# A change to a kernel

A Trainium2 kernel in raw Bass. Each change is traced through the code before it is run; then its result is given, and at the end why.

## The inputs

From the reference program:

~~~python
D_MODEL = 1024
BATCH = 1
SEQ = 512
DEPTH = 2
MIX_WIDTH = D_MODEL
MLA_HEADS = 8
MLA_NOPE_DIM = 64
MLA_ROPE_DIM = 32
MLA_V_DIM = 64
MLA_Q_LORA = 384
MLA_KV_LORA = 256
MLA_WIDTH = MLA_HEADS * MLA_V_DIM
ROPE_THETA = 10000.0
Q_BLOCK = 128
CONV_CH = MIX_WIDTH - MLA_WIDTH
CONV_GROUPS = 8
CONV_K = 31
IN_COLS = MLA_Q_LORA + MLA_KV_LORA + MLA_ROPE_DIM + 2 * CONV_CH
D_FF = 2816
FFN_CONV_K = 3
EPS = 1e-6
N_MIXERS = 2
N_SSD_LAYERS = (DEPTH + 1) // 2
N_HGRN_LAYERS = DEPTH // 2
SSD_EXPAND = 2
SSD_D_INNER = SSD_EXPAND * D_MODEL
SSD_HEAD_DIM = 64
SSD_N_HEADS = SSD_D_INNER // SSD_HEAD_DIM
SSD_N_GROUPS = 4
SSD_HEADS_PER_GROUP = SSD_N_HEADS // SSD_N_GROUPS
SSD_D_STATE = 128
SSD_CONV_WIDTH = 4
SSD_CHUNK = 128
SSD_BC_DIM = SSD_N_GROUPS * SSD_D_STATE
SSD_CONV_DIM = SSD_D_INNER + 2 * SSD_BC_DIM
SSD_IN_DIM = SSD_D_INNER + SSD_CONV_DIM + SSD_N_HEADS
HGRN_EXPAND = 128
HGRN_N_HEADS = D_MODEL // HGRN_EXPAND
HGRN_HEAD_V = D_MODEL // HGRN_N_HEADS
def setup_inputs(seed=0):
    out = dict(first_inputs(seed))
    for name, value in second_inputs(seed + 1).items():
        if name != "x":
            out[name + "_2"] = value
    return out
def setup_inputs(seed=0):
    import zlib
    import numpy as np
    out = dict(_drawn_inputs(seed))
    spreads = {}
    factors = {'g_mix': 8.0,
     'g_q': 8.0,
     'g_kv': 8.0,
     'b_dw_conv': 4.575,
     'g_conv_ln': 8.0,
     'b_conv_ln': 8.0,
     'g_ffn': 4.776,
     'b_dw_ffn': 4.981,
     'g_final': 2.945,
     'ssd_conv_b_2': 6.57,
     'ssd_d_2': 8.0,
     'ssd_norm_w_2': 8.0,
     'hgrn_norm_w_2': 8.0}
    for name, (base, spread) in spreads.items():
        noise = np.random.default_rng([zlib.crc32(name.encode()), seed]).standard_normal(out[name].shape)
        drawn = base * np.exp(spread * noise) if base else spread * noise
        out[name] = __import__('jax').numpy.asarray(drawn.astype(out[name].dtype))
    for name, factor in factors.items():
        out[name] = (out[name] * factor).astype(out[name].dtype)
    return out
~~~

## The kernel

This version passes the check below. Parts that the changes do not touch are left out, as marked.

~~~python
import math
from contextlib import ExitStack
import numpy as np
import concourse.bass as bass
from concourse import mybir
F32 = mybir.dt.float32
F32R = mybir.dt.float32r
I32 = mybir.dt.int32
U8 = mybir.dt.uint8
ALU = mybir.AluOpType
ACT = mybir.ActivationFunctionType
AX = mybir.AxisListType.X
P = 128
S = 512
TT = S // P
D = 1024
KD = D // P
DEPTH = 2
HEADS, NOPE, ROPE, VDIM = 8, 64, 32, 64
QK = NOPE + ROPE
Q_LORA, KV_LORA = 384, 256
KQ, KKV = Q_LORA // P, KV_LORA // P
CONV_CH, CONV_K = 512, 31
CT = CONV_CH // P
# ... lines 25 to 30 left out
BLK = 8 * P
R = 4
# ... lines 33 to 64 left out
C_NW = C_DS + DI // P
C_LG = C_NW + DI // P
C_LB = C_LG + 4 * KD
C_LOW = C_LB + 4 * KD
C_HN = C_LOW + HH
NPRM = C_HN + 1
# ... lines 71 to 82 stand in the diff
LBLK = W_IN + W_KV + W_UQ + W_O + W_UP + W_DN
O_KV = W_IN
O_UQ = O_KV + W_KV
O_WO = O_UQ + W_UQ
O_UP = O_WO + W_O
O_DN = O_UP + W_UP
assert LBLK % R == 0 and O_UP % R == 0 and O_WO % R == 0
NB1 = DEPTH * LBLK
assert NB1 % R == 0
# ... lines 92 to 119 left out
TILES = [(0, "dt")] + [(0, c) for c in CONV_T]
# ... lines 121 to 134 left out
def program(nc, xT, wts, prm_d, pos_d, ident_d, tri_d, lev_d, pT, out):
    es = ExitStack()
    with es:
        def sem(name):
            return es.enter_context(nc.semaphore(name))
        top = [16512]
        def at(name, shape, dt=F32, off=None):
            size = int(np.prod(shape[1:])) * mybir.dt.size(dt)
            if off is None:
                off = top[0]
                top[0] += (size + 31) // 32 * 32
            return nc.alloc_sbuf_tensor_at(name, shape, dt, offset=off), off
        w_raw, _ = at("w_raw", [P, R, BLK])
        w_hi, _ = at("w_hi", [P, R, BLK], F32R)
        w_lo, _ = at("w_lo", [P, R, BLK], F32R)
        xres, _ = at("xres", [P, KD, S])
        x_hi, o_xhi = at("x_hi", [P, KD, S], F32R)
        x_lo, o_xlo = at("x_lo", [P, KD, S], F32R)
        ident, _ = at("ident", [P, P])
        ones, _ = at("ones", [P, P])
        rope_cs, o_rope = at("rope_cs", [P, S])
        rstd, _ = at("rstd", [P, S])
# ... lines 157 to 175 stand in the diff
        p_t, _ = at("p_t", [P, 2, TT, S], F32, o_xlo)
# ... lines 177 to 182 stand in the diff
        kvf, _ = at("kvf", [P, KKV, S], F32, o_uhi)
        cqf, _ = at("cqf", [P, KQ, S], F32, o_uhi + 2 * 2048)
        cq_hi, _ = at("cq_hi", [P, KQ, S], F32R)
        cq_lo, _ = at("cq_lo", [P, KQ, S], F32R)
        kv_hi, _ = at("kv_hi", [P, KKV, S], F32R)
        kv_lo, _ = at("kv_lo", [P, KKV, S], F32R)
        mrow, _ = at("mrow", [P, 2, S], F32R, o_uhi)
        ptmp, _ = at("ptmp", [P, 2, S], F32, o_uhi + 10240)
        q_hi, o_qhi = at("q_hi", [P, 2, S], F32R)
        q_lo, _ = at("q_lo", [P, 2, S], F32R)
        a_sb, _ = at("a_sb", [P, S], F32, o_qhi)
        g_sb, _ = at("g_sb", [P, S], F32, o_qhi + 2048)
        sg_sb, _ = at("sg_sb", [P, S], F32, o_qhi + 4096)
        qf, _ = at("qf", [P, S])
        wtmp, _ = at("wtmp", [P, S], F32, o_yc + 3 * 2048)
        krlo, _ = at("krlo", [P, S], F32R, o_qhi + 6144)
        mixer_end = top[0]
        top[0] = big
        f_hi, _ = at("f_hi", [P, FT, S], F32R)
        f_lo, _ = at("f_lo", [P, FT, S], F32R)
        xn, _ = at("xn", [P, 2, S])
        yz0, _ = at("yz0", [P, 2, S], F32, o_sq)
        yz1, _ = at("yz1", [P, 1, S])
        yz2, _ = at("yz2", [P, 1, S], F32, o_ssum)
        yz = [(yz0[:, 0, :], yz0[:, 1, :]), (yz1[:, 0, :], yz2[:, 0, :])]
        sgz, _ = at("sgz", [P, S], F32, o_root)
        ffn_end = top[0]
        top[0] = big
        y, o_y = at("y", [P, DI // P, S])
        xs, o_work = at("xs", [P, 2, GT, S])
        xdt, _ = at("xdt", [P, TT, GT * P])
        wx, _ = at("wx", [P, TT - 1, GT * P])
        hst, _ = at("hst", [P, TT - 1, GT * P])
        bT, _ = at("bT", [P, S])
        cT, _ = at("cT", [P, 2, S])
        b_l, _ = at("b_l", [P, TT - 1, P])
        cb, _ = at("cb", [P, S])
        seg, _ = at("seg", [P, 2, S])
        ctu, _ = at("ctu", [P, 2, S - P])
        cs, _ = at("cs", [P, S])
        cs_hi, _ = at("cs_hi", [P, S], F32R)
        cs_lo, _ = at("cs_lo", [P, S], F32R)
        csT, _ = at("csT", [P, TT, SH])
        dtT, _ = at("dtT", [P, TT, SH])
        w_t, _ = at("w_t", [P, TT, SH])
        dec, _ = at("dec", [P, TT, SH])
        cend, _ = at("cend", [P, TT, SH], F32, o_y + 4 * 2048)
        ident_r, _ = at("ident_r", [P, SH], F32R)
        aex, _ = at("aex", [P, 1])
        tri, _ = at("tri", [P, P], F32, o_onr)
        ssd_end = top[0]
        dtw = [at(f"dtw{i}", [P, S], F32, o_y + (8 + i) * 2048)[0] for i in range(8)]
        y2_hi, _ = at("y2_hi", [P, 8, S], F32R, o_work)
        y2_lo, _ = at("y2_lo", [P, 8, S], F32R, o_work + 16384)
        top[0] = big
        a_hi, _ = at("a_hi", [P, HF, S], F32R)
        a_lo, _ = at("a_lo", [P, HF, S], F32R)
        rl, _ = at("rl", [P, 2, S])
        sqf, _ = at("sqf", [P, 2, S])
        pf, _ = at("pf", [P, KP, S])
        p_hi, _ = at("p_hi", [P, KP, S], F32R)
        p_lo, _ = at("p_lo", [P, KP, S], F32R)
        sgp, _ = at("sgp", [P, 2, S])
        mlp_end = top[0]
        top[0] = big
        xg_hi, _ = at("xg_hi", [P, KD, S], F32R)
        xg_lo, _ = at("xg_lo", [P, KD, S], F32R)
        o_hi, o_lo = x_hi, x_lo
        qT, _ = at("qT", [P, S])
        sk, _ = at("sk", [P, S])
        kw, _ = at("kw", [P, 2, S])
        qw, _ = at("qw", [P, 2, S])
        fch, _ = at("fch", [P, 2, 2 * S])
        vT, _ = at("vT", [P, S])
        vt, _ = at("vt", [P, TT, P])
        sgh, _ = at("sgh", [P, 2, S])
        dg, _ = at("dg", [P, TT, P])
        offd, _ = at("offd", [P, 2, 384])
        osq, _ = at("osq", [P, S])
        ov, _ = at("ov", [P, S])
        rn, _ = at("rn", [P, S])
        lev, _ = at("lev", [P, DIAG, P], I32)
# ... lines 265 to 267 left out
        ps = [es.enter_context(nc.psum_tensor(f"ps{i}", [P, S], F32)) for i in range(8)]
# ... lines 269 to 277 left out
        x_split = sem("x_split")
        x_sq = sem("x_sq")
        sq_used = sem("sq_used")
        sum_ready = sem("sum_ready")
        stat_ready = sem("stat_ready")
# ... lines 283 to 294 left out
        ot_done, o_round, o_split = sem("ot_done"), sem("o_round"), sem("o_split")
        tap = sem("tap")
        u1_ready, ptap, pconv_done = sem("u1_ready"), sem("ptap"), sem("pconv_done")
        yc_ready, ln_ready, u_ready, u_round, u_split = (sem("yc_ready"), sem("ln_ready"),
                                                                 sem("u_ready"), sem("u_round"), sem("u_split"))
# ... lines 300 to 355 left out
        def _(pool):
            def split(n):
# ... lines 358 to 361 left out
                nc.gpsimd.tensor_scalar(w_hi[:, s, :], w_raw[:, s, :], 1.0, 0.0, ALU.mult, ALU.add).then_inc(w_rounded[s], 1)
# ... lines 363 to 365 left out
            def conv_steps(l):
                c, pc, done = POOL_CH, l * LPC + PL, l * (2 * CONV_K - 2)
                y1 = yconv[:, c, :]
                def scaled(k):
                    w = prm[:, pc + L_CW + c * CONV_K + k, :]
                    if k == 0:
                        pool.wait_ge(u1_ready, l + 1)
                        ins = nc.gpsimd.tensor_scalar(y1, upad[:, c, k:k + S], w, prm[:, pc + L_CB + c, :], ALU.mult, ALU.add)
                    else:
                        if k >= 3:
                            pool.wait_ge(ptap, done + 2 * k - 2)
                        ins = nc.gpsimd.tensor_scalar(ptmp[:, k % 2, :], upad[:, c, k:k + S], w, None, ALU.mult)
                    ins.then_inc(ptap, 1)
                def added(k):
                    pool.wait_ge(ptap, done + 2 * k)
                    nc.gpsimd.tensor_tensor(y1, y1, ptmp[:, k % 2, :],
                                            ALU.add).then_inc(ptap if k < CONV_K - 1 else pconv_done, 1)
                scaled(0)
                scaled(1)
                yield
                for k in range(2, CONV_K):
                    scaled(k)
                    added(k - 1)
                    yield
                added(CONV_K - 1)
                yield
# ... lines 392 to 397 stand in the diff
            for n in range(DEPTH * LBLK, NBLK):
                split(n)
        @block.tensor
        def _(pe):
            def block_in(n):
                s = n[1] % R
                pe.wait_ge(w_split[s], n[0] + (n[1] // R + 1))
                return s
            passed = [R - 1]
            def three(out, whi, wlo, xhi, xlo, first, last):
                mm = nc.tensor.matmul(out, whi, xhi, start=first, stop=False)
                if passed:
                    mm.then_inc(w_used[passed.pop(0)], 1)
                mm = nc.tensor.matmul(out, whi, xlo, start=False, stop=False)
                if passed:
                    mm.then_inc(w_used[passed.pop(0)], 1)
                return nc.tensor.matmul(out, wlo, xhi, start=False, stop=last)
# ... lines 415 to 418 left out
            def stat(out, l, k):
                pe.wait_ge(sum_ready, l * 6 + (k + 1))
                nc.tensor.matmul(out, ones[:, :], ssum[:, :], start=True, stop=True).then_inc(stat_ready, 1)
            def row_stat(out, l, k, extra=None):
                pe.wait_ge(sum_ready, l * 6 + (k + 1))
                for tt in range(TT):
                    c = slice(tt * P, (tt + 1) * P)
                    mm = nc.tensor.matmul(out[:, tt:tt + 1], (root if k <= 0 else ssum)[:, c], ones[:, 0:1], start=True,
                                          stop=extra is None)
                    if extra is not None:
                        mm = nc.tensor.matmul(out[:, tt:tt + 1], root[:, c], ecol[:, extra, :], start=False, stop=True)
                mm.then_inc(stat_ready, 1)
            def row_factor(out, n):
                pe.wait_ge(root_used, n + 2)
                for tt in range(TT):
                    mm = nc.tensor.matmul(out[:, tt * P:(tt + 1) * P], rowm[:, 1, tt:tt + 1].to_broadcast([P, P]), ident[:, :],
                                          start=True, stop=True)
                mm.then_inc(factor_ready, 1)
# ... lines 437 to 440 left out
            with pe.Fori(0, DEPTH) as l:
                lb = l * (LBLK // R)
                entered = {}
                for t, kt in IN_STEPS:
# ... lines 445 to 449 left out
                    if t < 2:
                        pe.wait_ge(x_split, l * 2 * KD + (kt + 1))
# ... lines 452 to 467 left out
                    if t == T_KR:
                        pe.wait_ge(kvn_ready, l * KKV + KKV)
# ... lines 470 to 473 left out
                pe.wait_ge(kv_split, l * KKV + KKV)
# ... lines 475 to 481 left out
                def query(h):
                    bank(0, l * BU[0] + 1)
                    s = block_in((lb, O_UQ + h // 2))
                    for kt in range(KQ):
                        c = (h % 2) * Q_LORA + kt * P
                        mm = three(ps[0][:, :], w_hi[:, s, c:c + P], w_lo[:, s, c:c + P],
                                   cq_hi[:, kt, :], cq_lo[:, kt, :], kt == 0, kt == KQ - 1)
                    mm.then_inc(acc_ready, 1)
                    if h % 2:
                        passed.append(s)
# ... lines 492 to 501 left out
                def coarse(h, qt):
                    n = 4 * h + qt
                    if qt == 0:
                        pe.wait_ge(q_round, l * HEADS + (h + 1))
                    if n == 0:
                        for b in (1, 2):
                            pe.wait_ge(acc_free[b], l * BU[b] + 1 + uses[b])
                        pe.wait_ge(k_split, l * HEADS + HEADS)
                        pe.wait_ge(kr_split, l * 2 + 2)
                    if n >= 2:
                        pe.wait_ge(max_ready, l * 32 + (n - 1))
                    nc.tensor.matmul(ps[1 + n % 2][:, :], q_hi[:, h % 2, qt * P:(qt + 1) * P], k_hi[:, h, :],
                                     start=True, stop=True).then_inc(top_done, 1)
                def max_row(h):
                    pe.wait_ge(max_ready, l * 32 + (4 * h + 4))
                    nc.tensor.transpose(ps[1][0:TT, 0:P], negmax[:, h % 2, :], ident[:, :]).then_inc(mt_done, 1)
                def scores(h, kt):
                    n = 4 * h + kt
                    if kt == 0:
                        pe.wait_ge(q_split, l * HEADS + (h + 1))
                        pe.wait_ge(shift_ready, l * HEADS + (h + 1))
                    if n < 2:
                        pe.wait_ge(v_ready, l * TT + TT - n)
                    else:
                        pe.wait_ge(exp_done, l * 32 + (n - 1))
                    c = slice(kt * P, (kt + 1) * P)
                    out = ps[3 + kt % 2][:, :]
                    three(out, k_hi[:, h, c], k_lo[:, h, c], q_hi[:, h % 2, :], q_lo[:, h % 2, :], True, False)
                    nc.tensor.matmul(out, ones_r[:, :], mrow[:, h % 2, :], start=False, stop=True).then_inc(sc_ready, 1)
                def weighted(h, qt):
                    if qt == 0:
                        pe.wait_ge(exp_done, l * 32 + (4 * h + 4))
                        if h == 0:
                            pe.wait_ge(v_ones, l + 1)
                        else:
                            pe.wait_ge(o_read, l * HEADS + h)
                    for kt in range(TT):
                        mm = nc.tensor.matmul(ps[5][:, qt * VW:(qt + 1) * VW], p_t[:, h % 2, kt, qt * P:(qt + 1) * P],
                                              v_sb[:, kt, h, :], start=kt == 0, stop=kt == TT - 1)
                    if qt == TT - 1:
                        mm.then_inc(pv_done, 1)
                def turned(p):
                    bank(0, l * BU[0] + 1)
                    pe.wait_ge(o_read, l * HEADS + 2 * p + 2)
                    for qt in range(TT):
                        mm = nc.tensor.transpose(ps[0][:, qt * P:(qt + 1) * P], o_sb[:, p % 2, qt, :], ident[:, :])
                    mm.then_inc(ot_done, 1)
                pe.wait_ge(cq_split, l * KQ + KQ)
                query(0)
                values(0)
                values(1)
                coarse(0, 0)
# ... lines 554 to 566 stand in the diff
                            for c in [next(ahead, None)]:
                                if c:
                                    coarse(*c)
                        if h:
                            weighted(h - 1, kt)
                        if kt == 0 or not h:
                            for c in [next(ahead, None)]:
                                if c:
# ... lines 575 to 613 stand in the diff
                for j in range(3):
                    bank(j, l * BU[j] + 1)
                    first_up.append(block_in((lb, O_UP + j)))
                for kt in range(KD):
                    pe.wait_ge(x_split, l * 2 * KD + (KD + kt + 1))
                    for j, s in enumerate(first_up):
                        mm = three(ps[j][:, :], w_hi[:, s, kt * P:(kt + 1) * P], w_lo[:, s, kt * P:(kt + 1) * P],
                                   x_hi[:, kt, :], x_lo[:, kt, :], kt == 0, kt == KD - 1)
                        if kt == KD - 1:
                            mm.then_inc(acc_ready, 1)
                            passed.append(s)
                bank(3, l * BU[3] + 1)
                s = block_in((lb, O_UP + 3))
                for kt in range(KD):
                    mm = three(ps[3][:, :], w_hi[:, s, kt * P:(kt + 1) * P], w_lo[:, s, kt * P:(kt + 1) * P],
                               x_hi[:, kt, :], x_lo[:, kt, :], kt == 0, kt == KD - 1)
                mm.then_inc(acc_ready, 1)
                passed.append(s)
                with pe.Fori(1, FT // 2) as i:
                    for j in range(4):
                        pe.wait_ge(acc_free[j], l * BU[j] + i + uses[j])
                        s = block_in((lb + i, O_UP + j))
# ... lines 636 to 682 left out
            def provisional(k):
                pe.wait_ge(t_new, 4 * k + 1)
                nc.tensor.matmul(ps[4][:, :], half_mean[:, :], ssum[:, :], start=True, stop=True).then_inc(mean_done, 1)
# ... lines 686 to 745 left out
            def norm_sum(g):
                out = misc("sum", g)
                pe.wait_ge(gsum_ready, g + 1)
                nc.tensor.matmul(out[:, :], ones[:, :], ssum[:, :], start=True, stop=True).then_inc(misc_done, 1)
# ... lines 750 to 753 left out
            for kt in range(KD):
                pe.wait_ge(x_split, DEPTH * 2 * KD + KD + kt + 1)
# ... lines 756 to 761 left out
            ahead = tile_steps(TILES[3:])
# ... lines 763 to 978 left out
        def _(act):
            def rounded(m, gain):
                nc.scalar.activation(x_hi[:, m, :], xres[:, m, :], ACT.Identity, bias=0.0, scale=gain).then_inc(x_round, 1)
            def square(i, n, src):
                act.wait_ge(sq_used, n if i == 0 else n - 1)
                nc.scalar.activation(sq[:, i % 2, :], src, ACT.Square).then_inc(x_sq, 1)
            NSQ = KKV + KQ + CT + 2 * KD
# ... lines 986 to 998 left out
            with act.Fori(0, DEPTH) as l:
                lq = l * NSQ + KD
                lr = l * 5
                pc = l * LPC + PL
                def sqrt(bank, k, n, bias, widen=1):
                    act.wait_ge(stat_ready, l * 6 + (k + (2 if k >= 3 else 1)))
                    act.wait_ge(root_used, lr + (k + 1))
                    nc.scalar.activation(rowm[:, 0, :], bank[:, 0:TT], ACT.Sqrt, bias=bias, scale=widen / n).then_inc(root_ready, 1)
# ... lines 1007 to 1014 left out
                def sigmoid(c):
                    act.wait_ge(gate_ready, l * CT + (c + 1))
# ... lines 1017 to 1028 left out
                act.wait_ge(kvn_ready, l * KKV + KKV)
# ... lines 1030 to 1036 left out
                act.wait_ge(cqn_ready, l * KQ + KQ)
# ... lines 1038 to 1054 left out
                    act.wait_ge(sc_ready, l * 36 + (tt + 1))
                    nc.scalar.activation(v_sb[:, tt, :, 0:VDIM], ps[4 - tt % 2][:, :].rearrange("p (h d) -> p h d", h=HEADS),
                                         ACT.Copy).then_inc(v_ready, 1)
                def shift(h):
                    act.wait_ge(mt_done, l * HEADS + (h + 1))
                    for qt in range(TT):
# ... lines 1061 to 1066 stand in the diff
                    values(tt)
                act.wait_ge(mrow_zero, l + 1)
                shift(0)
                query_round(1)
                for h in range(HEADS):
                    if h >= 2:
                        act.wait_ge(pv_done, l * HEADS + (h - 1))
                    for kt in range(TT):
                        act.wait_ge(sc_ready, l * 36 + (TT + 4 * h + kt + 1))
                        nc.scalar.activation(p_t[:, h % 2, kt, :], ps[3 + kt % 2][:, :], ACT.Exp).then_inc(exp_done, 1)
                        if kt == 2 and h >= 3 and h % 2:
# ... lines 1078 to 1093 stand in the diff
                                         bias=prm[:, pc + (L_LB + c), :]).then_inc(u_ready, 1)
                    act.wait_ge(u_ready, l * CT + (c + 1))
                    nc.scalar.activation(u_hi[:, c, :], yconv[:, c, :], ACT.Copy).then_inc(u_round, 1)
                for m in range(KD):
                    act.wait_ge(x_new, l * 2 * KD + (m + 1))
                    square(m, lq + (KKV + KQ + CT + m), xres[:, m, :])
                sqrt(ps[4], 4, D, epsc[:, :])
# ... lines 1101 to 1124 left out
            act.wait_ge(stat_ready, DEPTH * 6 + 1)
            act.wait_ge(root_used, DEPTH * 5 + 1)
            nc.scalar.activation(rowm[:, 0, :], ps[4][:, 0:TT], ACT.Sqrt, bias=epsc[:, :], scale=1.0 / D).then_inc(root_ready, 1)
# ... lines 1128 to 1168 left out
            def norm_root(g):
                n = MISC_AT[("sum", g, 0)]
                act.wait_ge(misc_done, n + 1)
                AC.activation(root[:, :], ps[6 + n % 2][:, :], ACT.Sqrt, bias=eps2[:, :], scale=1.0 / (GT * P)).then_inc(root2_ready, 1)
# ... lines 1173 to 1245 left out
            def layer_norm(k):
# ... lines 1247 to 1252 left out
                AC.activation(row[:, 3, :], row[:, 2, :], ACT.Sqrt, bias=eps2[:, :]).then_inc(root2_ready, 1)
# ... lines 1254 to 1301 left out
            def query(h):
                act.wait_ge(acc_ready, X_H + 4 * h + 2)
                if h:
                    act.wait_ge(hd_done, h)
                AC.activation(qT[:, :], ps[1][:, :], ACT.Copy).then_inc(q2_ready, 1)
# ... lines 1307 to 1309 left out
            def recurrence(h):
# ... lines 1311 to 1337 left out
                AC.activation(root[:, :], ps[5][:, :], ACT.Sqrt, bias=eps2[:, :], scale=1.0 / P).then_inc(root2_ready, 1)
# ... lines 1339 to 1348 left out
        def _(dve):
            V = nc.vector
            def split_x(m, n, gain):
                dve.wait_ge(x_round, n + 1)
                V.scalar_tensor_tensor(x_lo[:, m, :], xres[:, m, :], gain, x_hi[:, m, :].bitcast(F32), ALU.mult,
                                       ALU.subtract).then_inc(x_split, 1)
            def add_square(i, last, n, sums, acc=ssum):
                dve.drain()
                dve.wait_ge(x_sq, n + 1)
                if i == 0:
                    if not (isinstance(sums, int) and sums == 0):
                        dve.wait_ge(stat_ready, sums)
                    ins = V.tensor_copy(acc[:, :], sq[:, i % 2, :])
                else:
                    ins = V.tensor_tensor(acc[:, :], acc[:, :], sq[:, i % 2, :], ALU.add)
                ins.then_inc(sq_used, 1)
                if last:
                    dve.drain().then_inc(sum_ready, 1)
            NSQ = KKV + KQ + CT + 2 * KD
# ... lines 1368 to 1417 left out
            with dve.Fori(0, DEPTH) as l:
                la = l * A_ALL
                lq = l * NSQ + KD
# ... lines 1421 to 1429 left out
                nstep = [0]
                PER = CONV_K + 1
                def conv(n):
                    for _ in range(n):
                        i, k = divmod(nstep[0], PER)
                        if i == len(CONV_BY_DVE):
                            return
                        c = CONV_BY_DVE[i]
                        done = l * PER * len(CONV_BY_DVE) + nstep[0]
                        a, w = ps[6 + k % 2][:, :], prm[:, pc + (L_CW + c * CONV_K + k), :] if k < CONV_K else None
                        if k < 2 and i:
                            dve.wait_ge(tap, done - 1)
                        if k == 0:
                            ins = V.tensor_scalar(a, upad[:, c, k:k + S], w, prm[:, pc + (L_CB + c), :], ALU.mult, ALU.add)
                        elif k == 1:
                            ins = V.tensor_scalar(a, upad[:, c, k:k + S], w, None, ALU.mult)
                        elif k < CONV_K:
                            dve.wait_ge(tap, done - 1)
                            ins = V.scalar_tensor_tensor(a if k < CONV_K - 1 else yconv[:, c, :], upad[:, c, k:k + S], w, a,
                                                         ALU.mult, ALU.add)
                        else:
                            dve.wait_ge(tap, done)
                            ins = V.tensor_tensor(yconv[:, c, :], yconv[:, c, :], a, ALU.add)
                        ins.then_inc(tap, 1)
                        nstep[0] += 1
                def gated(c):
                    dve.wait_ge(sig_ready, l * CT + (c + 1))
# ... lines 1457 to 1494 left out
                for i in range(KKV):
                    dve.wait_ge(kv_round, l * KKV + (i + 1))
# ... lines 1497 to 1509 left out
                V.tensor_tensor(qf[64:128, :], qf[64:128, :], a_sb[64:128, :], ALU.add).then_inc(kr_ready, 1)
# ... lines 1511 to 1518 left out
                for i in range(KQ):
                    dve.wait_ge(cq_round, l * KQ + (i + 1))
# ... lines 1521 to 1531 left out
                for h in range(HEADS):
                    dve.wait_ge(k_round, l * HEADS + (h + 1))
                    r0, b = (h % 2) * 64, K_BANK[h // 2]
                    ins = V.tensor_tensor(k_lo[0:64, h, :], ps[b][r0:r0 + 64, :], k_hi[0:64, h, :].bitcast(F32), ALU.subtract)
# ... lines 1536 to 1538 left out
                def query(h):
                    dve.drain()
                    acc(A_Q + h)
                    V.tensor_tensor(qf[:, :], ps[0][:, :], rope_cs[:, :], ALU.mult).then_inc(qf_ready, 1)
                    dve.drain().then_inc(acc_free[0], 1)
                def query_split(h):
                    dve.wait_ge(q_round, l * HEADS + (h + 1))
                    V.tensor_tensor(q_lo[:, h % 2, :], qf[:, :], q_hi[:, h % 2, :].bitcast(F32),
                                    ALU.subtract).then_inc(q_split, 1)
                def row_max(h, qt):
                    n = 4 * h + qt
                    dve.wait_ge(top_done, l * 32 + (n + 1))
                    V.tensor_reduce(negmax[:, h % 2, qt:qt + 1], ps[1 + n % 2][:, :], AX, ALU.max, negate=True).then_inc(max_ready, 1)
                def o_part(h):
                    dve.wait_ge(pv_done, l * HEADS + (h + 1))
                    o = ps[5][:, 0:TT * VW].rearrange("p (t c) -> p t c", t=TT)
                    V.reciprocal(rowinv[:, :].unsqueeze(2), o[:, :, VDIM:])
                    dve.drain()
                    V.tensor_tensor(o_sb[:, h // 2 % 2, :, (h % 2) * VDIM:(h % 2 + 1) * VDIM], o[:, :, 0:VDIM],
                                    rowinv[:, :].unsqueeze(2).to_broadcast([P, TT, VDIM]), ALU.mult).then_inc(o_read, 1)
                def o_lo_part(p):
                    dve.wait_ge(o_round, l * 4 + (p + 1))
                    V.tensor_tensor(k_lo[:, 2 * p, :], ps[0][:, :], k_hi[:, 2 * p, :].bitcast(F32),
                                    ALU.subtract).then_inc(o_split, 1)
                    dve.drain().then_inc(acc_free[0], 1)
                query(0)
                conv(2)
                query_split(0)
                for qt in range(TT):
                    row_max(0, qt)
                conv(1)
# ... lines 1570 to 1617 stand in the diff
                                    ALU.subtract).then_inc(u_split, 1)
                def residual(m, b, index, n, gain, sqn, sums, total=ssum):
                    acc(index)
                    ins = V.tensor_tensor(xres[:, m, :], ps[b][:, :], xres[:, m, :], ALU.add)
                    ins.then_inc(x_new, 1)
                    if b < 4:
# ... lines 1624 to 1627 left out
                for m in range(KD):
                    residual(m, W_O_BANK[m], A_WO + m, None, None, lq + (KKV + KQ + CT + m), l * 6 + 5)
                inverse(4)
                dve.wait_ge(factor_ready, l * 5 + 5)
                def normal(m):
                    if m >= 2:
                        dve.wait_ge(x_split, l * 2 * KD + (KD + m - 1))
# ... lines 1635 to 1637 left out
                for m in range(KD):
# ... lines 1639 to 1641 left out
                    V.tensor_tensor(x_lo[:, m, :], xn[:, m % 2, :], x_hi[:, m, :].bitcast(F32), ALU.subtract).then_inc(x_split, 1)
# ... lines 1643 to 1648 left out
                for i in range(FT):
                    b = 2 * (i % 2)
                    for z in range(2):
# ... lines 1652 to 1654 left out
                        V.scalar_tensor_tensor(yv[:, 1:S], ps[b + z][:, 0:S - 1], prm[:, pc + (L_FW + f * 3), :], yv[:, 1:S],
                                               ALU.mult, ALU.add).then_inc(side, 1)
                    if i:
                        gated_product(i - 1)
                    for z in (1, 0):
# ... lines 1660 to 1662 left out
                        V.scalar_tensor_tensor(yv[:, 0:S - 1], ps[b + z][:, 1:S], prm[:, pc + (L_FW + 2 + f * 3), :],
                                               yv[:, 0:S - 1], ALU.mult, ALU.add).then_inc(yg_ready if z == 0 else acc_free[b + 1], 1)
# ... lines 1665 to 1675 left out
            for m in range(KD + 1):
# ... lines 1677 to 1679 left out
                if m:
                    dve.wait_ge(x_round, (DEPTH * 2 + 1) * KD + m)
                    V.tensor_tensor(x_lo[:, m - 1, :], xres[:, m - 1, :], x_hi[:, m - 1, :].bitcast(F32),
                                    ALU.subtract).then_inc(x_split, 1)
# ... lines 1684 to 1696 left out
            def conv_sides(g, c):
# ... lines 1698 to 1700 left out
                for back in range(1, SCONV):
                    ins = V.scalar_tensor_tensor(d[:, back:], ps[b][:, 0:S - back], prm[:, col + SCONV - 1 - back, :], d[:, back:],
# ... lines 1703 to 1708 left out
            V.tensor_scalar(w[0], ps[0][0:SH, :], prm[0:SH, C_DTB, :], None, ALU.add).then_inc(acc_free[0], 1)
# ... lines 1710 to 1713 left out
            V.tensor_scalar(w[2], w[1], 1.0, None, ALU.add).then_inc(small_dve, 1)
# ... lines 1715 to 1755 left out
            def pair(g, p):
# ... lines 1757 to 1759 left out
                V.scalar_tensor_tensor(xs[:, g % 2, p, :], xs[:, g % 2, p, :], prm[:, C_DS + n, :], ps[4 + p % 2][:, :],
                                       ALU.mult, ALU.add).then_inc(y_read, 1)
                dve.drain()
                V.tensor_tensor(y[:, n, :], xs[:, g % 2, p, :], y[:, n, :], ALU.mult).then_inc(yz_ready, 1)
            def add_squares(g, p):
                dve.wait_ge(lsq_ready, GT * g + p + 1)
                if p == 1:
                    V.tensor_tensor(ssum[:, :], sq[:, 0, :], sq[:, 1, :], ALU.add).then_inc(lsq_used, 1)
                    dve.drain().then_inc(lsq_used, 1)
                else:
                    V.tensor_tensor(ssum[:, :], ssum[:, :], sq[:, p % 2, :], ALU.add).then_inc(lsq_used, 1)
# ... lines 1771 to 1791 left out
            for g in range(GROUPS):
# ... lines 1793 to 1810 left out
                for c in (1, 2):
# ... lines 1812 to 1817 left out
                    V.tensor_tensor(hst[:, c, :], hst[:, c, :], ps[6 + n % 2][:, :], ALU.add).then_inc(h_ready, 1)
# ... lines 1819 to 1845 left out
            def add_centred(k, index, scale):
                H = KD // 2
                for m in range(H):
                    add_to(m, index, scale)
                    if m:
                        ins = V.tensor_tensor(ssum[:, :], ssum[:, :] if m > 1 else xres[:, 0, :], xres[:, m, :], ALU.add)
# ... lines 1852 to 1859 left out
                def add_in(m):
                    ins = V.tensor_tensor(ssum[:, :], ssum[:, :] if m > 1 else xres[:, 0, :], xres[:, m, :], ALU.add)
# ... lines 1862 to 1864 left out
                    V.tensor_tensor(root[:, :], root[:, :] if m > 1 else sq[:, 0, :], sq[:, m % 2, :],
                                    ALU.add).then_inc(lsq_used, 1)
# ... lines 1867 to 1872 left out
                for m in range(H, KD):
                    dve.wait_ge(acc_ready, index + m + 1)
                    V.tensor_tensor(xres[:, m, :], xres[:, m, :], ps[m % 4][:, :], ALU.add).then_inc(xc_ready, 1)
# ... lines 1876 to 1878 left out
            def layer_norm(k):
# ... lines 1880 to 1890 left out
                def scaled(m):
                    V.scalar_tensor_tensor(xres[:, m, :], xres[:, m, :], prm[:, C_LG + k * KD + m, :], ps[4][:, :], ALU.mult, ALU.mult)
                def low(m):
                    dve.wait_ge(ln_ready2, k * 2 * KD + m + 1)
                    V.scalar_tensor_tensor(x_lo[:, m, :], xres[:, m, :], prm[:, C_LB + k * KD + m, :],
                                           x_hi[:, m, :].bitcast(F32), ALU.add, ALU.subtract).then_inc(x2_split, 1)
# ... lines 1897 to 1899 left out
                for m in range(KD):
                    dve.drain()
                    V.scalar_tensor_tensor(xres[:, m, :], ps[5][:, :], prm[:, C_LG + k * KD + m, :], xres[:, m, :], ALU.mult,
                                           ALU.add).then_inc(lnu_ready, 1)
# ... lines 1904 to 1934 left out
            def gate(L):
                dve.drain()
                dve.wait_ge(ln_ready2, (2 * L + 2) * 2 * KD)
                for m in range(KD):
# ... lines 1939 to 1942 left out
                    ins = V.tensor_tensor(xres[:, m, :], xres[:, m, :], sgp[:, m % 2, :], ALU.add)
# ... lines 1944 to 2061 left out
def lay_out(ins):
# ... lines 2063 to 2065 left out
    for l in range(DEPTH):
# ... lines 2067 to 2082 left out
        wo = tiles_of(ins["w_o"][l])
        wo = np.concatenate([wo[m, 4 * half:4 * half + 4] for half, m0 in W_O_ORDER for m in (m0, m0 + 1)])
# ... lines 2085 to 2110 left out
    stream.append(blocks_of(tiles_of(np.concatenate(parts, axis=1)).reshape(-1, P, P), 8))
# ... lines 2112 to 2172 left out
~~~

## The check

Each version is built for the chip and then run in the instruction-level simulator with its race detector on. The run must end, and the outputs must be finite and agree with the reference within bounds. A version can fail by a data race, a semaphore race, a deadlock, NaN or inf, wrong values, a read of memory that it has not written, or a refusal by the build. The simulator fills memory that was never written with NaN and refuses most reads of bytes that still belong to an earlier tile. The race detector takes semaphore waits and drains, with what follows from them, as order. Queue order serves between TensorE's matmuls and transposes, except in the row-tile case below; on another engine it does not order a compute instruction's write after an earlier compute instruction's read, whatever the distance. It also counts as data races, when nothing orders them, two engines on one PSUM bank and 32-partition quadrant, reads included; two matmuls from different row tiles of one tiling mode into one bank and quadrant; and two Pool instructions in which different Q7 cores both read or both write the same 16 partitions, the cores being counted from each operand's start partition. A wait on an engine's compute instruction covers its earlier compute instructions. Most reads of SBUF or PSUM bytes last written under another tensor's name are refused, padding included.

## Change 1, to the kernel above

~~~diff
--- before.py
+++ after.py
@@ -71,12 +71,12 @@
 IN_ORDER = ["a0", "g0", "a1", "g1", "kv0", "kv1", "q0", "q1", "q2", "kr", "a2", "g2", "a3", "g3"]
 T_KV, T_Q, T_KR = 4, 6, 9
 W_O_ORDER = [(0, 0), (0, 2), (0, 4), (1, 0), (1, 2), (1, 4), (0, 6), (1, 6)]
-W_O_BANK = [0, 1, 2, 3, 4, 5, 0, 1]
+W_O_BANK = [1, 2, 3, 4, 0, 5, 1, 2]
 VW = VDIM + 1
 K_BANK = [2, 3, 5, 1]
 POOL_CH = 2
 CONV_BY_DVE = [0, 1, 3]
-POOL_TAPS = {15: 3, 17: 12, 18: 9, 19: 7}
+POOL_TAPS = {15: 3, 17: 4, 19: 24}
 W_IN, W_KV, W_UQ, W_O, W_UP, W_DN = 14, 2, 4, 8, 2 * FT, 24
 IN_STEPS = ([(0, 0), (0, 1), (0, 2), (1, 0), (1, 1), (0, 3), (1, 2), (1, 3)]
             + [(t, kt) for kt in range(4, KD) for t in (0, 1)] + [(t, kt) for t in range(2, W_IN) for kt in range(KD)])
@@ -157,19 +157,19 @@
         root, o_root = at("root", [P, S])
         ssum, o_ssum = at("ssum", [P, S])
         sq, o_sq = at("sq", [P, 2, S])
+        ones_r, o_onr = at("ones_r", [P, P], F32R)
         prm, _ = at("prm", [P, NPRM, 1])
-        epsc, _ = at("epsc", [P, 1])
-        turn, _ = at("turn", [P, 1])
         negmax, _ = at("negmax", [P, 2, TT])
         rowinv, _ = at("rowinv", [P, TT])
-        ones_r, o_onr = at("ones_r", [P, P], F32R)
-        eps2, _ = at("eps2", [P, 1])
+        consts, _ = at("consts", [P, 4])
+        epsc, turn, eps2 = consts[:, 0:1], consts[:, 1:2], consts[:, 2:3]
         half_mean, _ = at("half_mean", [P, P], F32, o_rope)
         row, _ = at("row", [P, 6, TT], F32, o_rope + 512)
         lbt, o_lbt = at("lbt", [P, 3, HH])
         rowm, _ = at("rowm", [P, 2, TT], F32, o_lbt)
         ecol, _ = at("ecol", [P, 2, 1], F32, o_lbt + 32)
         ebias, _ = at("ebias", [P, 2, 1], F32, o_lbt + 64)
+        top[0] = (top[0] + 127) // 128 * 128
         big = top[0]
         v_sb, _ = at("v_sb", [P, TT, HEADS, VW], F32, o_xhi)
         o_sb, _ = at("o_sb", [P, 2, TT, P], F32, o_xhi + TT * HEADS * VW * 4)
@@ -177,6 +177,7 @@
         k_hi, _ = at("k_hi", [P, HEADS, S], F32R)
         k_lo, _ = at("k_lo", [P, HEADS, S], F32R)
         upad, _ = at("upad", [P, CT, S + 2 * CPAD])
+        top[0] = (top[0] + 127) // 128 * 128
         yconv, o_yc = at("yconv", [P, CT, S])
         u_hi, o_uhi = at("u_hi", [P, CT, S], F32R)
         u_lo, _ = at("u_lo", [P, CT, S], F32R)
@@ -392,6 +393,8 @@
             for l in range(DEPTH):
                 steps = conv_steps(l)
                 for n in range(LBLK):
+                    if l == 0 and n == 2:
+                        pool.wait_ge(x_split, KD)
                     split(l * LBLK + n)
                     for _ in range(POOL_TAPS.get(n, 0)):
                         next(steps)
@@ -554,13 +557,13 @@
                 coarse(0, 1)
                 values(2)
                 coarse(0, 2)
+                coarse(0, 3)
                 values(3)
                 passed += [s0, s1]
-                coarse(0, 3)
+                max_row(0)
                 query(1)
-                max_row(0)
-                for h in range(HEADS):
-                    ahead = iter([(h + 1, qt) for qt in range(TT)] if h + 1 < HEADS else [])
+                for h in range(HEADS - 1):
+                    ahead = iter([(h + 1, qt) for qt in range(TT)])
                     for kt in range(TT):
                         scores(h, kt)
                         if kt:
@@ -575,39 +578,56 @@
                                     coarse(*c)
                         if kt == 1 and h >= 3 and h % 2:
                             turned(h // 2 - 1)
-                    if h + 1 < HEADS:
-                        max_row(h + 1)
+                    max_row(h + 1)
                     if h + 2 < HEADS:
                         query(h + 2)
-                for qt in range(TT):
-                    weighted(HEADS - 1, qt)
-                turned(HEADS // 2 - 1)
-                for n, (half, m0) in enumerate(W_O_ORDER):
-                    s = block_in((lb, O_WO + n))
-                    ring = range(3) if n == 0 else range(4)
-                    for m, kts in [(m0, ring), (m0 + 1, ring)] + ([(m0, range(3, 4)), (m0 + 1, range(3, 4))] if n == 0 else []):
+                def mixed(n, ms, kts):
+                    half, m0 = W_O_ORDER[n]
+                    for m in ms:
                         b = W_O_BANK[m]
                         if half == 0 and kts[0] == 0 and b < 4:
                             bank(b, l * BU[b] + 1)
                         for kt in kts:
-                            if m == 0:
-                                if half == 0:
-                                    pe.wait_ge(o_split, l * 4 + (kt + 1))
-                                else:
-                                    pe.wait_ge(u_split, l * CT + (kt + 1))
+                            if half == 0:
+                                pe.wait_ge(o_split, l * 4 + (kt + 1))
+                            elif m == 0:
+                                pe.wait_ge(u_split, l * CT + (kt + 1))
                             c = ((m - m0) * 4 + kt) * P
                             yh, yl = (u_hi[:, kt, :], u_lo[:, kt, :]) if half else (k_hi[:, 2 * kt, :], k_lo[:, 2 * kt, :])
-                            mm = three(ps[b][:, :], w_hi[:, s, c:c + P], w_lo[:, s, c:c + P], yh, yl,
+                            mm = three(ps[b][:, :], w_hi[:, wo[n], c:c + P], w_lo[:, wo[n], c:c + P], yh, yl,
                                        half == 0 and kt == 0, half == 1 and kt == 3)
                         if half:
                             mm.then_inc(acc_ready, 1)
-                    passed.append(s)
-                    if n == 0:
-                        stat(ps[6][:, :], l, 3)
-                    if n == 1:
-                        row_stat(ps[7], l, 4)
-                    if n == 2:
-                        row_factor(ps[7], l * 5 + 3)
+                last, wo = HEADS - 1, {}
+                stat(ps[6][:, :], l, 3)
+                for kt in range(TT):
+                    if kt == 0:
+                        weighted(last - 1, 0)
+                    scores(last, kt)
+                    if kt:
+                        weighted(last - 1, kt)
+                    if kt == 1:
+                        turned(last // 2 - 1)
+                wo[0] = block_in((lb, O_WO))
+                mixed(0, [0], [0, 1])
+                for qt in range(TT):
+                    weighted(last, qt)
+                row_stat(ps[7], l, 4)
+                mixed(0, [0], [2])
+                mixed(0, [1], [0, 1, 2])
+                row_factor(ps[7], l * 5 + 3)
+                turned(HEADS // 2 - 1)
+                wo[1] = block_in((lb, O_WO + 1))
+                mixed(1, [2, 3], [0, 1, 2])
+                mixed(0, [0, 1], [3])
+                passed.append(wo[0])
+                mixed(1, [2, 3], [3])
+                passed.append(wo[1])
+                for n in range(2, len(W_O_ORDER)):
+                    wo[n] = block_in((lb, O_WO + n))
+                    m0 = W_O_ORDER[n][1]
+                    mixed(n, [m0, m0 + 1], [0, 1, 2, 3])
+                    passed.append(wo[n])
                 row_stat(ps[4], l, 5)
                 row_factor(ps[4], l * 5 + 4)
                 first_up = []
@@ -1061,6 +1081,9 @@
                         ins = nc.scalar.activation(mrow[0:TT, h % 2, qt * P:(qt + 1) * P], ps[1][0:TT, 0:P], ACT.Copy,
                                                    scale=ident[0:TT, qt:qt + 1])
                     ins.then_inc(shift_ready, 1)
+                def conv_square(c):
+                    act.wait_ge(yc_ready, l * CT + (c + 1))
+                    square(c, lq + (KKV + KQ + c), yconv[:, c, :])
                 values(0)
                 query_round(0)
                 for tt in range(1, TT):
@@ -1078,16 +1101,17 @@
                             p = h // 2 - 1
                             act.wait_ge(ot_done, l * 4 + (p + 1))
                             nc.scalar.activation(k_hi[:, 2 * p, :], ps[0][:, :], ACT.Copy).then_inc(o_round, 1)
+                            if h == HEADS - 1:
+                                conv_square(0)
                     if h + 1 < HEADS:
                         shift(h + 1)
                     if h + 2 < HEADS:
                         query_round(h + 2)
+                for c in range(1, CT):
+                    conv_square(c)
+                sqrt(ps[7], 3, CONV_CH, epsc[:, :])
                 act.wait_ge(ot_done, l * 4 + 4)
                 nc.scalar.activation(k_hi[:, HEADS - 2, :], ps[0][:, :], ACT.Copy).then_inc(o_round, 1)
-                for c in range(CT):
-                    act.wait_ge(yc_ready, l * CT + (c + 1))
-                    square(c, lq + (KKV + KQ + c), yconv[:, c, :])
-                sqrt(ps[7], 3, CONV_CH, epsc[:, :])
                 for c in range(CT):
                     act.wait_ge(ln_ready, l * CT + (c + 1))
                     nc.scalar.activation(yconv[:, c, :], yconv[:, c, :], ACT.Silu,
@@ -1570,48 +1594,54 @@
                 query(1)
                 conv(2)
                 query_split(1)
-                for h in range(HEADS):
-                    if h + 1 < HEADS:
-                        for qt in range(TT):
-                            row_max(h + 1, qt)
-                            conv(1)
-                        if h >= 3 and h % 2:
+                for h in range(HEADS - 1):
+                    for qt in range(TT):
+                        if h == HEADS - 2 and qt == 2:
+                            conv(PER * 3)
+                            assert nstep[0] == PER * len(CONV_BY_DVE)
+                            dve.drain()
+                            dve.wait_ge(stat_ready, l * 6 + 3)
+                            V.tensor_tensor(ssum[:, :], yconv[:, 0, :], yconv[:, 1, :], ALU.add)
+                        row_max(h + 1, qt)
+                        conv(1)
+                        if qt == 2 and h >= 3 and h % 2:
                             o_lo_part(h // 2 - 1)
-                        conv(3)
-                        if h:
-                            o_part(h - 1)
-                        if h + 2 < HEADS:
-                            query(h + 2)
-                            conv(2)
-                            query_split(h + 2)
-                    else:
-                        conv(1)
-                        o_lo_part(h // 2 - 1)
-                        conv(3)
+                        if h == HEADS - 2 and qt == 2:
+                            dve.drain()
+                            V.tensor_tensor(ssum[:, :], ssum[:, :], yconv[:, 3, :], ALU.add)
+                            dve.drain()
+                            dve.wait_ge(pconv_done, l + 1)
+                            V.tensor_tensor(ssum[:, :], ssum[:, :], yconv[:, POOL_CH, :], ALU.add).then_inc(sum_ready, 1)
+                    conv(3)
+                    if h:
                         o_part(h - 1)
-                        conv(PER * 3)
-                        assert nstep[0] == PER * len(CONV_BY_DVE)
-                        dve.drain()
-                        dve.wait_ge(stat_ready, l * 6 + 3)
-                        V.tensor_tensor(ssum[:, :], yconv[:, 0, :], yconv[:, 1, :], ALU.add)
-                        dve.drain()
-                        V.tensor_tensor(ssum[:, :], ssum[:, :], yconv[:, 3, :], ALU.add)
-                        dve.drain()
-                        dve.wait_ge(pconv_done, l + 1)
-                        V.tensor_tensor(ssum[:, :], ssum[:, :], yconv[:, POOL_CH, :], ALU.add).then_inc(sum_ready, 1)
-                o_part(HEADS - 1)
-                o_lo_part(HEADS // 2 - 1)
-                dve.wait_ge(stat_ready, l * 6 + 4)
-                for c in range(CT):
+                    if h + 2 < HEADS:
+                        query(h + 2)
+                        conv(2)
+                        query_split(h + 2)
+                def centred(c):
                     V.scalar_tensor_tensor(yconv[:, c, :], ps[6][:, :], -1.0 / CONV_CH, yconv[:, c, :], ALU.mult,
                                            ALU.add).then_inc(yc_ready, 1)
+                dve.wait_ge(stat_ready, l * 6 + 4)
+                centred(0)
+                centred(1)
+                o_lo_part(HEADS // 2 - 2)
+                o_part(HEADS - 2)
+                centred(2)
+                centred(3)
                 for c in range(CT):
                     add_square(c, c == CT - 1, lq + (KKV + KQ + c), l * 6 + 4)
+                o_part(HEADS - 1)
                 inverse(3)
                 dve.wait_ge(factor_ready, l * 5 + 4)
-                for c in range(CT):
+                def scaled(c):
                     V.scalar_tensor_tensor(yconv[:, c, :], yconv[:, c, :], prm[:, pc + (L_LG + c), :], ps[7][:, :],
                                            ALU.mult, ALU.mult).then_inc(ln_ready, 1)
+                scaled(0)
+                scaled(1)
+                o_lo_part(HEADS // 2 - 1)
+                scaled(2)
+                scaled(3)
                 for c in range(CT):
                     dve.wait_ge(u_round, l * CT + (c + 1))
                     V.tensor_tensor(u_lo[:, c, :], yconv[:, c, :], u_hi[:, c, :].bitcast(F32),
~~~

### Trace

1. Hunks in order.
 - `W_O_BANK` becomes [1,2,3,4,0,5,1,2]; `POOL_TAPS` becomes {15:3, 17:4, 19:24}.
 - `ones_r` moves up; `epsc`, `turn`, `eps2` become columns of `consts`; `big` and `yconv` are rounded to 128 bytes.
 - Pool gains a wait `x_split >= KD` before block 2.
 - PE: `coarse(0,3)` goes before `values(3)`, and `max_row(0)` before `query(1)`.
 - PE tail: head 7 leaves the loop and `mixed` interleaves the output projection with `stat`, `row_stat`, `row_factor`, `turned`.
 - ACT: `conv_square(0)` moves inside head 7; the other squares and `sqrt(ps[7],3)` go before the last `o_round`.
 - DVE: conv sum at h=6, qt=2; `o_lo_part` after row_max 2; `centred` and `scaled` interleaved with `o_part` and `o_lo_part`.

2. Pool taps. `conv_steps` yields once for k=0,1, then for k=2..30 (29 times), then once at the end: 31. The new table sums to 3+4+24=31, so `next(steps)` never overruns and `pconv_done` still fires. All 31 now end behind `split(19)`. Slot 3 for block 19 is freed by block 15, whose slot is in `passed += [s0, s1]` and is popped by the first products of `query(1)`. Nothing there needs head 6, so the DVE wait `pconv_done >= l + 1` at h=6 can be met.

3. Pool wait on `x_split`. It stands before block 2 of layer 0. PE's early steps use t=0 and 1, hence blocks 0 and 1, and `split_x` needs only `x_round`. The eight splits precede the layer loop in left-out lines; in the printed code nothing feeding them needs block 2. It closes as a delay.

4. Space. With CPAD=15 (its line is left out), `upad` takes 4*542*4=8672 bytes, so `yconv` gains 32 of padding. Mixer beyond `big`: 32768+32768+8672+8192+16384+12288+8192+8192+2048 = 129504 less the aliased parts? Corrected in the next step.

5. `k_hi` and `k_lo` are 16384 each, so the mixer sum is 32768+8672+8192+16384+12288+8192+8192+2048=96736, with padding 96768. Three 32-byte constants become one: -64 before rounding. The old `big` was 132512, so the mixer ended at 132512+96736=229248; less 64 is 132448, which rounds to 132480, and 132480+96768=229248, the same end. It still fits.
 The FFN region is 96256, smaller. The other regions start at `big`, which is 32 bytes lower than before, and have no padding inside, so they fit as before.

6. `consts`. `epsc[:, :]` now slices an access pattern, as `o[:, :, VDIM:]` in `o_part` already slices one. Only columns 0 to 2 have names. The setup writes are left out; they go through these names. `tri` at `o_onr` still covers exactly the 512 bytes of `ones_r`.

7. PE opening. `coarse(0,3)` waits max_ready 2, given by `row_max(0,1)`, which needs no `values(3)`. `max_row(0)` waits max_ready 4; DVE does all four `row_max(0,·)` before its `query(1)`, so no cycle. Could `coarse(1,0)` overwrite ps[1] before ACT's `shift(0)` has read it? `scores(0,0)` waits `shift_ready` earlier on PE. Closed.

8. Bank ownership in the new tail.
 - Bank 1 (m=0): last readers are row_max(7,2) and `shift(7)`; `max_row(7)` waits max_ready 32 and `scores(7,0)` waits shift_ready 8.
 - Bank 2 (m=1): covered by max_ready 32.
 - Banks 3 and 4 (m=2,3): `weighted(7,0)` waits exp_done 32 before `mixed(1,...)`.
 - Bank 0 (m=4): `bank(0,...)` waits for the last `o_lo_part`.
 - Bank 5 (m=5): `turned(3)` waits o_read 8.
 - m=6 and 7 reuse banks 1 and 2 behind `bank`, freed by the residuals of m=0 and 1.

 Totals per bank change: bank 0 loses one use, bank 2 gains one. `BU` is defined in left-out lines; no printed line shows a constant that disagrees.

9. Accumulation flags. For m=0 the calls are kts [0,1], [2], [3], then half 1. `start` is true only at half 0, kt 0; `stop` at half 1, kt 3. No other matmul touches banks 1 and 2 between. `passed.append(wo[0])` follows the last use of that slot. The half-1 order is still m=0..7, matching DVE's `acc(A_WO + m)`.

10. Deadlock, head 7, all four queues.
 - DVE at h=6, qt=2 needs `stat_ready` 3, tap counts, row_max(7,2) in between and then Pool; then row_max(7,3), `o_part(5)` (pv_done 6, from PE's h=6 trip).
 - PE: `max_row(7)`, `stat` (sum_ready 4), `weighted(6,0)`, `scores(7,0)`. At kt=1, `turned(2)` needs o_read 6, from `o_part(5)`.
 - ACT at h=7, kt=2: ot_done 3, then `conv_square(0)` waits yc_ready from `centred(0)`, which needs only stat_ready 4. `scores(7,3)` needs exp_done 30, that is exp(7,1), so PE up to `scores(7,3)` is not behind this wait.
 - DVE: `o_lo_part(2)` gets o_round 3, `o_part(6)` gets pv_done 7, then centred 2 and 3.
 - PE: `mixed(0,[0],[0,1])` needs o_split 2, met at h=5; `weighted(7)` needs o_read 7; `row_stat` needs sum_ready 5.
 - ACT squares 1..3 alternate with `add_square`; `sqrt` waits stat_ready 5.
 - DVE `o_part(7)` has pv_done 8, since `weighted(7)` precedes `row_stat`. `inverse(3)`, then `row_factor`, then `turned(3)`; ACT o_round 4; DVE `o_lo_part(3)` after scaled(1). No cycle.

11. DVE hazards. Could `centred(0)` overwrite `yconv` under the ssum additions? Their last one increments `sum_ready`, PE's `stat` follows it, and DVE waits stat_ready 4: ordered. Each ssum addition has a drain before it. `rowinv`: between `o_part(5)` and `o_part(6)` stands the drain ending `o_lo_part(2)`; between 6 and 7, those of `add_square`. `scaled` overwrites `yconv` after the x_sq waits, so ACT's squares have read.

12. Banks 6 and 7. `stat` writes ps[6] after `sum_ready`, which covers DVE's convolution accesses to both banks. ACT reads ps[7] in `sqrt`; `row_factor` rewrites it behind `root_used`. Closed by that chain.

13. Aliases. `u_hi` channels 0 and 1 lie on `mrow`. ACT writes `u_hi` after ot_done 4, which follows PE's last `scores`. `u_lo` lies on `ptmp`, whose Pool use ends at `pconv_done`. `k_hi[:,6]` is rewritten after ot_done 4, past `scores(6)`.

14. `o_lo_part` moved inside the row maxima. At h=3, DVE waits o_round 1 after row_max(4,2). ACT reaches it after exp(3,2); `scores(3,2)` needs exp_done, and `turned(0)` at kt=1 needs o_read 2. None waits on row_max(4,3). The order on `acc_free[0]` stays query(4), o_lo(0), query(5).

15. Weighing. No fault was found in the printed lines. The riskiest new access is the early write of bank 1 by `mixed(0, [0], [0, 1])`, closed by `shift_ready` in `scores(7,0)` and by max_ready in `max_row(7)`. The remaining doubt is whether the left-out `BU` follows `W_O_BANK`. The forecast is a pass.

Verdict before the run: it passes the check (chance of passing: 82 in 100).

### Result

The version passed the check. It also gave the right result on a Trainium2 chip.

## Why change 1 passed

A near version failed with a data race:

~~~text
RaceCondition: Single-core race (core 0)
READ(ssum_60) without proper synchronization with prior op WRITE(ssum_60) which is DVE instruction #247, but this READ is only synchronized with DVE instructions through #246.
Prior Instruction I-16256 : DVE TensorTensor wait:S[stat_ready]>=R[DVE_tmp_16253] out=[dt.float32@ssum_60_set:[[512, 128], [1, 512]]] in=[dt.float32@yconv_79_set:[[2048, 128], [1, 512]], dt.float32@yconv_79_set+512:[[2048, 128], [1, 512]]] op=AluOpType.add 
Current Instruction I-16261 : DVE TensorTensor out=[dt.float32@ssum_60_set:[[512, 128], [1, 512]]] in=[dt.float32@ssum_60_set:[[512, 128], [1, 512]], dt.float32@yconv_79_set+1536:[[2048, 128], [1, 512]]] op=AluOpType.add 
~~~

From that version to this one:

~~~diff
--- before.py
+++ after.py
@@ -1608,4 +1608,5 @@
                             o_lo_part(h // 2 - 1)
                         if h == HEADS - 2 and qt == 2:
+                            dve.drain()
                             V.tensor_tensor(ssum[:, :], ssum[:, :], yconv[:, 3, :], ALU.add)
                             dve.drain()
~~~

The change pulls the `yconv` sum into DVE's row maxima at h=6, qt=2. The first addition writes `ssum`, then come `row_max(7, 2)` and a `conv(1)` that issues nothing, since the assert above says all steps are done; `o_lo_part` is skipped because 6 is even. The second addition reads `ssum`. Neither that distance nor `row_max`'s `top_done` wait orders the pair: `coarse(7, 2)` is released by an earlier `max_ready`, likely issued before the first addition. The `dve.drain()` before the second addition orders it, as the later drain does for the third.

The near version differs only by that drain. Its message names the pair: I-16256 writes `ssum_60` from two `yconv_79` channels after the `stat_ready` wait, and I-16261 reads it, synchronised only through #246 while the write is #247.

The deciding rule is the checker's (off TensorE, drains and waits are order, queue order is not), shown by the message. The Trainium skill's Vector engine page agrees that a same-engine read-after-write is unsafe by itself, though it measured one intervening DVE operation removing the stale read, so harm from the near version on a chip is unclear and not run. The version here gave the right result on a chip.

The trace in hindsight. The forecast was right. Step 11 decided it: "Each ssum addition has a drain before it" holds for all three, though it did not single out the pair now separated by `row_max(7, 2)`. Step 4's "129504" counts `k_hi` and `k_lo` twice; step 5 replaces it with 96736, which recounts correctly. The 31 taps, max_ready 32, o_read 6, 7 and 8, and exp_done 30 recount from the code.

Steps resting on left-out lines include 2 (`s0`, `s1`), 3 (the eight splits before the loop), 4 (CPAD), 6 (constant writes) and 8 (`BU`). The result settles the `BU` doubt of step 15, the space and the absence of a deadlock.

To carry over. When a chain of same-engine Vector additions is split and other instructions are placed between its links, check that a drain or a covering wait still stands between each write of the accumulator and its next read.
